# A change to a kernel

A Trainium2 kernel in raw Bass. Each change is traced through the code before it is run; then its result is given, and at the end why.

## The inputs

From the reference program:

~~~python
D_MODEL = 1024
BATCH = 1
SEQ = 512
DEPTH = 1
DEC_BATCH = 8
DEC_SEQ = 1
PAST_LEN = 4096
PAGE_SIZE = 128
MIX_WIDTH = D_MODEL
LRU_WIDTH = MIX_WIDTH // 2
LRU_HEADS = 8
LRU_HEAD_DIM = LRU_WIDTH // LRU_HEADS
CONV_WIDTH = 4
LRU_C = 8.0
MLA_WIDTH = MIX_WIDTH - LRU_WIDTH
MLA_HEADS = 8
QK_NOPE_DIM = 64
QK_ROPE_DIM = 32
QK_HEAD_DIM = QK_NOPE_DIM + QK_ROPE_DIM
V_HEAD_DIM = MLA_WIDTH // MLA_HEADS
Q_LORA_RANK = 256
KV_LORA_RANK = 128
ROPE_THETA = 10000.0
ATTN_SCALE = QK_HEAD_DIM ** -0.5
D_FF = 2816
FFN_CONV_WIDTH = 3
Q_BLOCK = 128
EPS = 1e-6
IN_COLS = 2 * LRU_WIDTH + Q_LORA_RANK + KV_LORA_RANK + QK_ROPE_DIM
IN_SPLITS = (LRU_WIDTH, 2 * LRU_WIDTH, 2 * LRU_WIDTH + Q_LORA_RANK,
             2 * LRU_WIDTH + Q_LORA_RANK + KV_LORA_RANK)
kernel_name = 'hymba_rglru_mla_convffn_adaln_step'
~~~

The reference program's inputs, by name, type and shape:

~~~text
x_prompt: float32 [1, 512, 1024]
x_sample: float32 [8, 1, 1024]
cache_kv_latent: float32 [1, 320, 128, 128]
cache_k_rope: float32 [1, 320, 128, 32]
state_lru_h: float32 [1, 8, 512]
state_lru_conv: float32 [1, 8, 3, 512]
state_ffn_conv: float32 [1, 8, 2, 5632]
page_table: int32 [8, 32]
c_prompt: float32 [1, 1024]
c_sample: float32 [8, 1024]
w_ada: float32 [1, 1024, 6144]
b_ada: float32 [1, 6144]
norm1_g: float32 [1, 1024]
w_in: float32 [1, 1024, 1440]
lru_conv_w: float32 [1, 4, 512]
lru_conv_b: float32 [1, 512]
lru_w_a: float32 [1, 8, 64, 64]
lru_b_a: float32 [1, 512]
lru_w_x: float32 [1, 8, 64, 64]
lru_b_x: float32 [1, 512]
lru_lambda: float32 [1, 512]
q_lora_norm_g: float32 [1, 256]
w_uq: float32 [1, 256, 768]
q_nope_norm_g: float32 [1, 64]
q_rope_norm_g: float32 [1, 32]
kv_lora_norm_g: float32 [1, 128]
k_rope_norm_g: float32 [1, 32]
w_ukv: float32 [1, 128, 1024]
k_nope_norm_g: float32 [1, 64]
lru_out_norm_g: float32 [1, 512]
mla_out_norm_g: float32 [1, 512]
w_o: float32 [1, 1024, 1024]
norm2_g: float32 [1, 1024]
w_up: float32 [1, 1024, 5632]
ffn_conv_w: float32 [1, 3, 5632]
ffn_conv_b: float32 [1, 5632]
w_down: float32 [1, 2816, 1024]
~~~

## The kernel

This version passes the check below. Parts that the changes do not touch are left out, as marked.

~~~python
import math
from contextlib import ExitStack
import concourse.bass as bass
from concourse import mybir
F32 = mybir.dt.float32
FR = mybir.dt.float32r
I32 = mybir.dt.int32
ALU = mybir.AluOpType
ACT = mybir.ActivationFunctionType
AX = mybir.AxisListType
RMAX = bass.bass_isa.ReduceOp.max
P = 128
D = 1024
KT = D // P
NP, NS = 512, 8
T = NP + NS
H = T // 2
LT = 4
# ... lines 19 to 98 left out
class Steps:
    def __init__(self, eng, sem):
        self.eng, self.sem, self.n, self.base = eng, sem, 0, 0
    def did(self, ins):
        ins.then_inc(self.sem, 1)
        self.n += 1
        return self.base + self.n
    def need(self, v):
        self.eng.wait_ge(self.sem, v)
    def seq(self, ins):
        self.need(self.did(ins))
    def enter(self, i, per):
        self.start, self.base, self.n, self.per = self.n, self.n + i * per, 0, per
    def leave(self, laps):
        assert self.n == self.per, (self.n, self.per)
# ... lines 114 to 123 stand in the diff
               "q2", "q3", "w11", "kv0", "kv1"])
# ... lines 125 to 131 stand in the diff
        jobs[name] = slot + 4 * used[slot]
        used[slot] += 1
    for name, slot in PREP_ORDER:
        jobs[name] = slot + 4 * used[slot]
        used[slot] += 1
    return jobs, used
J_IN, USED = number_jobs()
# ... lines 139 to 142 left out
J_ROW += [J_IN[f"r{n}"] for n in range(2, 6)]
J_COL += [J_IN[f"c{n}"] for n in range(2, 6)]
# ... lines 145 to 194 left out
def build(nc, t):
    with ExitStack() as ctx:
        def sb(name, shape, dt=F32):
            return ctx.enter_context(nc.sbuf_tensor(name, shape, dt))
# ... lines 199 to 201 left out
        def sem(name):
            return ctx.enter_context(nc.semaphore(name))
# ... lines 204 to 207 left out
        xT = sb("xT", [P, KT, T])
# ... lines 209 to 211 left out
        sq = sb("sq", [P, KT, T])
        rs = sb("rs", [P, T])
        modT = sb("modT", [P, 48, 9])
        gmod = sb("gmod", [P, KT, 9])
# ... lines 216 to 224 left out
        RW = sb("RW", [P, 12288])
        rb_at = -(-nc.sbuf_base // 32) * 32
        RB = sb("RB", [P, RB_SIZE])
        ring = RW[:, 0:8192].rearrange("p (c k n) -> p c k n", c=4, k=2)
        RA = RW[:, 8256:11328].rearrange("p (c k n) -> p c k n", c=3, k=KT)
        def C(name, w=P, rows=(0, P)):
            return cst[rows[0]:rows[1], CC[name]:CC[name] + w]
        ident, ones = C("ident"), C("ones")
# ... lines 233 to 246 left out
        XC, TI, AA, TA, GG = [RB[:, n:n + LT * T].rearrange("p (t n) -> p t n", t=LT) for n in (2092, 4172, 6252, 9040, 11120)]
# ... lines 248 to 329 left out
        hH, hL = parts_at("normed", [P, KT, T], h_at)
        actH, actL = parts_at("hidden", [P, FT, T], rb_at)
        h2 = RB[:, 2 * FF:2 * FF + KT * T].rearrange("p (k n) -> p k n", k=KT)
        h1 = RB[:, 6252:6252 + 2 * LT * T].rearrange("p (k n) -> p k n", k=KT)
        h1L = nc.alloc_sbuf_tensor_at("input_low", [P, KT, T], FR, offset=rw_at + 4 * 4096)
        wiH, wiL = parts_at("input_weights", [P, 2, KT, P], behind_at)
# ... lines 336 to 346 left out
        y_tok = [RB[:, D * n:D * n + D] for n in range(5)]
        ft_tok = sq[0:10, :, :].rearrange("p k n -> p (k n)")[:, 1536:1536 + 2 * D]
        assert 2 * FT * P <= KT * T + 1536
        def ft_width(n):
            return min(D, 2 * FF - D * n)
        ps = [ctx.enter_context(nc.psum_tensor(f"ps{i}", [P, 2, 512], F32)) for i in range(4)]
        psum_full = [sem(f"psum_full{i}") for i in range(4)]
        psum_free = [sem(f"psum_free{i}") for i in range(4)]
        def halves(j, rows=(0, P)):
            return ps[j % 4][rows[0]:rows[1], :, 0:H]
        def flat(j):
            return ps[j % 4][:, :, :].rearrange("p a b -> p (a b)")
        def two(ap):
            return ap.rearrange("p (a n) -> p a n", a=2)
        s_ident = sem("identity_in")
        s_cst = sem("other_consts_in")
        s_par = sem("params_in")
        s_x = [sem(f"x_in{h}") for h in range(2)]
        s_c = sem("conditions_in")
        s_nsum = sem("squares_added")
# ... lines 367 to 372 stand in the diff
        s_win = [sem(f"w_in_in{i}") for i in range(3)]
        s_bd = sem("gate_weights_in")
        s_bdz = sem("gate_weights_cleared")
        s_out = sem("outputs_stored")
        s_kept = sem("last_rows_stored")
        s_silu = sem("silu_c_done")
        s_sq = sem("squares_done")
        s_rs = sem("rstd_done")
        s_h = sem("normed_done")
# ... lines 382 to 447 left out
        s_wfhi = sem("first_output_weights_high")
        s_wflo = sem("first_output_weights_low")
        s_rhi = sem("recurrent_high")
        s_rlo = sem("recurrent_low")
        s_olr = sem("samples_latent_mix_in_psum")
        s_ol = sem("samples_latent_mix_done")
        s_wihi = sem("input_weights_high")
# ... lines 455 to 461 stand in the diff
        s_fst = sem("ffn_state_in")
        s_cv = sem("conv_done")
        s_ge = sem("gelu_gate_done")
        s_hid = sem("hidden_done")
        s_x2 = sem("x2_done")
        s_xcd = sem("x_conv_used")
        s_wq = sem("query_and_value_weights_in")
# ... lines 469 to 481 left out
        def full(eng, j, lap=0):
            eng.wait_ge(psum_full[j % 4], j // 4 + 1 + lap)
        def claim(eng, j, lap=0):
            if j // 4 >= 1 or not isinstance(lap, int):
                eng.wait_ge(psum_free[j % 4], j // 4 + lap)
        def free_value(j, lap=0):
            return j // 4 + 1 + lap
        def kslot(j):
            return ps[j % 3]
# ... lines 491 to 496 left out
        def bank(name):
            return ps[3][:, BANK[name], :]
# ... lines 499 to 506 left out
        def chunk_used(eng, c):
            if c % 4 == 3:
                full(eng, J_ROW[c // 4])
# ... lines 510 to 514 left out
        @block.sync
        def _(sp):
            x3 = t["x_prompt"].rearrange("b (a p) d -> p (b a) d", p=P)
            sp.dma_start(cst[:, 0:2 * P], t["consts"][:, 0:2 * P]).then_inc(s_ident, 16)
            sp.dma_start(c_tok[0:1, :], t["c_prompt"]).then_inc(s_c, 16)
            sp.dma_start(c_tok[1:9, :], t["c_sample"]).then_inc(s_c, 16)
            sp.dma_start(xs_tok, t["x_sample"].rearrange("b s d -> (b s) d")).then_inc(s_c, 16)
# ... lines 522 to 528 stand in the diff
            wi = t["w_in"].rearrange("l (k p) n -> p (l k) n", p=P)
            def w_in(n):
                m = WIN_ORDER[n]
                at, w = (0, P) if m < 11 else (NOPE, ROPE)
                if n >= 3:
                    sp.wait_ge(s_wilo, n - 2)
                sp.dma_start(RA[:, n % 3, :, at:at + w], wi[:, :, P * m:P * m + w]).then_inc(s_win[n % 3], 16)
            def x_half(h):
                sp.dma_start(x_tok[:, :, D // 2 * h:D // 2 * h + D // 2], x3[:, :, D // 2 * h:D // 2 * h + D // 2]).then_inc(s_x[h], 16)
            for c in range(8):
                if c >= 4:
                    chunk_used(sp, c - 4)
                modulation(c, c % 4, s_ada[c % 4])
# ... lines 542 to 556 stand in the diff
                for e in range(2):
                    sp.dma_start(BD[64 * e:64 * e + 64, g, :, 64 * e:64 * e + 64], w[e]).then_inc(s_bd, 16)
            def query_weights():
                sp.wait_ge(s_xcd, 1)
                sp.dma_start(WQ, t["w_uq"].rearrange("l (k p) n -> p (l k) n", p=P)).then_inc(s_wq, 16)
                sp.dma_start(wv, t["w_ukv"][0].rearrange("p (h n) -> p h n", h=HEADS)[:, :, NOPE:]).then_inc(s_wq, 16)
            for n, chunks in ((3, ()), (4, (2, 3)), (5, (4,)), (6, (5,)), (7, (6, 7)), (8, (8,)), (9, (9,)), (10, (10, 11)),
                              (11, (12,))):
                w_in(n)
                for c in chunks:
                    later_modulation(c)
                if n == 9:
                    query_weights()
            for c in range(13, 16):
                later_modulation(c)
# ... lines 572 to 574 left out
            for a in range(5):
                sp.wait_ge(psum_free[(J_LOUT[a]) % 4], free_value(J_LOUT[a]))
# ... lines 577 to 580 left out
            for a in range(5, 7):
                sp.wait_ge(psum_free[(J_LOUT[a]) % 4], free_value(J_LOUT[a]))
# ... lines 583 to 586 left out
            full(sp, J_COL[5])
# ... lines 588 to 612 left out
            def last_rows(r):
                for j in J_FT[2 * r:2 * r + 2]:
                    sp.wait_ge(psum_free[j % 4], free_value(j))
# ... lines 616 to 628 left out
            for n in range(5):
                sp.wait_ge(psum_free[(J_Y[n]) % 4], free_value(J_Y[n]))
# ... lines 631 to 637 left out
        def _(pool):
            nc.gpsimd.memset(BD[:, :, :, :], 0.0).then_inc(s_bdz, 1)
            def add_squares(first, n, squares, added):
                for k in range(1, n):
# ... lines 642 to 644 left out
                    nc.gpsimd.tensor_tensor(sq[:, first, :], sq[:, first, :], sq[:, first + k, :], ALU.add).then_inc(s_nsum, 1)
            def in_low(n):
                pool.wait_ge(s_wihi, n + 1)
                nc.gpsimd.tensor_tensor(wiL[:, n % 2, :, :], RA[:, n % 3, :, :], wiH[:, n % 2, :, :].bitcast(F32), ALU.subtract).then_inc(s_wilo, 1)
            pool.wait_ge(s_wilo, 2)
# ... lines 650 to 655 left out
            def fetch(dst, src, rows, done):
                nc.gpsimd.indirect_dma_start(dst.rearrange("p c d -> p (c d)"), None, src, bass.IndirectOffsetOnAxis(ap=rows, axis=0)).then_inc(done, 16)
# ... lines 658 to 723 left out
            with pool.Fori(0, FT // 2) as i:
                for e in range(2):
                    for g in range(2):
                        pool.wait_ge(psum_free[(up_job(2 * e + g)) % 4], free_value(up_job(2 * e + g), i))
                        nc.gpsimd.tensor_copy(UT[:, bass.ds(FT * g + 2 * i + e, 1), :], UU[e][:, g, NP:UW]).then_inc(s_ut, 1)
        @block.tensor
        def _(pe):
# ... lines 731 to 733 left out
            def both(j, lhsT, src, start, stop, rows=(0, P), lap=0):
                for h in range(2):
                    last = mm(ps[j % 4][rows[0]:rows[1], h, 0:H], lhsT, src[:, h * H:(h + 1) * H], start=start, stop=stop)
                return last
            def keep_busy(scratch, n):
                for _ in range(n):
                    mm(scratch, ones, cst[:, 0:2 * P], start=True, stop=True)
            spare = ps[3][:, 1, 0:2 * P]
# ... lines 742 to 745 left out
            last.then_inc(psum_full[J_C % 4], 1)
            def turn_x(k):
# ... lines 748 to 753 left out
                tr(flat(j)[:, NP:T], xs_tok[:, P * k:P * k + P], NS).then_inc(psum_full[j % 4], 1)
            def mod_chunk(n, q, arrived):
# ... lines 756 to 759 left out
                for kk in range(2):
                    k = 2 * q + kk
                    for g in range(4):
                        last = mm(flat(j)[32 * g:32 * g + 32, 0:256], cT[:, k, :], ring[:, q if n < 2 else q % 2, kk, 256 * g:256 * g + 256],
                                  start=(k == 0), stop=(k == KT - 1))
                last.then_inc(s_ada_used if q < 3 else psum_full[j % 4], 1)
            def later_chunk(c):
                mod_chunk(2 + c // 4, c % 4, (s_ada2[c % 2], 16 * (c // 2 + 1)))
            def mod_columns(n):
                j = J_COL[n]
                claim(pe, j)
                pe.wait_ge(psum_free[J_ROW[n] % 4], free_value(J_ROW[n]))
                for m in range(2):
                    last = tr(flat(j)[:, P * m:P * m + P], rows_of(n)[:, P * m:P * m + P], P)
                last.then_inc(psum_full[j % 4], 1)
            def norm_sum(j, n, base, first=0):
                claim(pe, j)
                for k in range(n):
                    pe.wait_ge(s_sq, base + k + 1)
                    last = both(j, ones, sq[:, first + k, :], k == 0, k == n - 1)
                last.then_inc(psum_full[j % 4], 1)
            def added_sum(j, tile, nth):
                claim(pe, j)
                pe.wait_ge(s_nsum, nth)
                both(j, ones, sq[:, tile, :], True, True).then_inc(psum_full[j % 4], 1)
            def first_chunk(n, q):
                mod_chunk(n, q, (s_ada[q], 16 * (n + 1)))
            pe.wait_ge(psum_free[J_C % 4], free_value(J_C))
            first_chunk(0, 0)
            first_chunk(0, 1)
            for k in range(4):
                turn_x(k)
            first_chunk(0, 2)
            for k in range(4, KT):
                turn_x(k)
            claim(pe, J_PAR)
            pe.wait_ge(s_par, 16 * 3)
            tr(flat(J_PAR)[:, 0:NROWS], par_rows[0:NROWS, 0, :], NROWS).then_inc(psum_full[J_PAR % 4], 1)
# ... lines 798 to 821 stand in the diff
                return last
            def w_in(n):
                m = WIN_ORDER[n]
                j = J_WIN[m]
                claim(pe, j)
                pe.wait_ge(s_wilo, n + 1)
# ... lines 828 to 836 stand in the diff
            mod_columns(2)
            w_in(5)
            later_chunk(7)
            pe.wait_ge(s_bd, 64)
            for g in range(2):
                for k in range(LT):
                    j = J_GATE[g * LT + k]
                    claim(pe, j)
                    pe.wait_ge(s_xc, k + 1)
                    both(j, BD[:, g, k, :], XC[:, k, :], True, True).then_inc(psum_full[j % 4], 1)
            claim(pe, J_GR)
            pe.wait_ge(s_cst, 16)
            pe.wait_ge(s_gdiag, 1)
            mm(flat(J_GR)[:, 0:ROPE], ones[NOPE:QK, :], gdiag, start=True, stop=True).then_inc(psum_full[J_GR % 4], 1)
            claim(pe, J_WT)
# ... lines 852 to 854 left out
            last.then_inc(psum_full[J_WT % 4], 1)
            w_in(6)
            later_chunk(8)
            later_chunk(9)
            norm_sum(J_NQ, 2, KT)
            w_in(7)
            later_chunk(10)
            mod_columns(3)
            norm_sum(J_NKV, 1, KT + 2, 2)
            w_in(8)
            later_chunk(11)
# ... lines 866 to 868 left out
            claim(pe, j)
            pe.wait_ge(s_sq, KT + 4)
            both(j, C("blk", QK, R)[:, NOPE:QK], sq[NOPE:QK, 3, :], True, True, R).then_inc(psum_full[j % 4], 1)
            w_in(9)
            later_chunk(12)
            later_chunk(13)
            def queries(a):
# ... lines 876 to 881 left out
                last.then_inc(psum_full[j % 4], 1)
            def keys_and_values(a):
# ... lines 884 to 886 left out
                mm(flat(j)[:, 512:1024], kvT[:, P * a:P * a + P], wv, start=True, stop=True).then_inc(psum_full[j % 4], 1)
# ... lines 888 to 894 left out
            last.then_inc(psum_full[J_QS % 4], 1)
# ... lines 896 to 898 left out
            both(j, C("perm", QK, R)[:, NOPE:QK], krT[NOPE:QK, :], True, True, R).then_inc(psum_full[j % 4], 1)
# ... lines 900 to 917 left out
            last.then_inc(psum_full[J_QST % 4], 1)
            def stored_rows(a):
# ... lines 920 to 923 left out
                mm(flat(j)[0:n, KV:KV + ROPE], krT[NOPE:QK, P * a:P * a + n], C("ident", QK, R)[:, NOPE:QK],
                   start=True, stop=True).then_inc(psum_full[j % 4], 1)
            def stored_columns(n, src, c0, w):
# ... lines 927 to 930 left out
                last.then_inc(psum_full[j % 4], 1)
# ... lines 932 to 934 left out
            pe.wait_ge(psum_free[J_WT % 4], free_value(J_WT))
            for h in range(HEADS):
                last = mm(flat(J_QA)[:, NS * h:NS * h + NS], keyT[0:NOPE, P * h:P * h + P], gq8[:, h, :], start=True, stop=True)
            last.then_inc(psum_full[J_QA % 4], 1)
            keys_and_values(3)
            claim(pe, J_SPREAD)
            mm(flat(J_SPREAD)[:, 0:NS * HEADS], C("spread", P, R), QRS[NOPE:QK, :, :], start=True, stop=True).then_inc(psum_full[J_SPREAD % 4], 1)
# ... lines 942 to 948 left out
            both(J_NLRU, ones, lru_sq[:, 0, :], True, True).then_inc(psum_full[J_NLRU % 4], 1)
# ... lines 950 to 1013 left out
            def spread_max(u):
                bclaim("mb", u)
                pe.wait_ge(s_am, u)
                mm(bank("mb")[:, 0:HEADS], ones[0:HEADS, :], dmax, start=True, stop=True).then_inc(is_full("mb"), 1)
# ... lines 1018 to 1092 left out
            def out_products(m, k):
# ... lines 1094 to 1096 left out
                if k == KT - 1:
                    last.then_inc(psum_full[j % 4], 1)
# ... lines 1099 to 1131 left out
            last.then_inc(psum_full[j % 4], 1)
# ... lines 1133 to 1150 left out
            both(J_N2, ones, sq[:, KT - 1, :], False, True).then_inc(psum_full[J_N2 % 4], 1)
# ... lines 1152 to 1157 left out
            last.then_inc(psum_full[j % 4], 1)
            def up_products(e, g, k):
                last = three(up_job(2 * e + g), wuH, wuL, KT * g + k, hH, hL, k, k == 0, k == KT - 1)
                if k == KT - 1:
                    last.then_inc(psum_full[up_job(2 * e + g) % 4], 1)
# ... lines 1163 to 1168 left out
            for k in range(KT):
                pe.wait_ge(s_hlo, KT + k + 1)
# ... lines 1171 to 1185 left out
            for m in range(KT):
# ... lines 1187 to 1195 left out
                last.then_inc(psum_full[j % 4], 1)
                if m % 2 == 1 and m < KT - 1:
                    pe.wait_ge(s_ut, 2 * FT)
                    for n in (m - 1, m):
# ... lines 1200 to 1203 left out
                        last.then_inc(psum_full[j % 4], 1)
            for n in range(5):
                j = J_Y[n]
                w = P if n < 4 else NS
                claim(pe, j)
                for k in range(KT):
                    if n == 0:
                        pe.wait_ge(s_x2, k + 1)
                    last = tr(flat(j)[0:w, P * k:P * k + P], xT[:, k, P * n:P * n + w], P)
                last.then_inc(psum_full[j % 4], 1)
        @block.scalar
        def _(act):
# ... lines 1216 to 1218 left out
            def rstd(j, width, rows=(0, P), lap=0, dst=None):
                full(act, j, lap)
                dst = rs[rows[0]:rows[1], :] if dst is None else dst
                A(two(dst), halves(j, rows), ACT.Ln, bias=epsc[rows[0]:rows[1], :], scale=1.0 / width).then_inc(psum_free[j % 4], 1)
                act.wait_ge(psum_free[j % 4], free_value(j, lap))
                return A(dst, dst, ACT.Exp, scale=-0.5)
# ... lines 1225 to 1229 left out
            A(gmod[:, :, :].rearrange("p k n -> p (k n)"), flat(J_C)[:, 0:72], ACT.Tanh, scale=0.5).then_inc(s_silu, 1)
            nc.scalar.preload_act_table_set("natural_log_exp_and_others")
            for k in range(KT):
                j = J_XT[k]
                act.wait_ge(psum_free[j % 4], free_value(j))
                A(sq[:, k, :], xT[:, k, :], ACT.Square).then_inc(s_sq, 1)
            def in_high(n):
                act.wait_ge(s_win[n % 3], 16 * (n // 3 + 1))
                if n >= 2:
                    full(act, J_WIN[WIN_ORDER[n - 2]])
# ... lines 1240 to 1254 stand in the diff
                in_high(n)
            def latent(m, dst):
                j = J_WIN[m]
                rows = (0, P) if m < 11 else (NOPE, QK)
                full(act, j)
                A(two(dst), halves(j, rows), ACT.Copy).then_inc(psum_free[j % 4], 1)
                act.wait_ge(psum_free[j % 4], free_value(j))
                A(sq[rows[0]:rows[1], m - 8, :], dst, ACT.Square).then_inc(s_sq, 1)
            latent(8, qlT[:, 0, 0:T])
            in_high(6)
            latent(9, qlT[:, 1, 0:T])
            act.wait_ge(s_sp, 3)
            for g, dst in ((0, TA), (1, TI)):
                for k in range(LT):
                    j = J_GATE[g * LT + k]
                    full(act, j)
                    A(two(dst[:, k, :]), halves(j), ACT.Tanh, bias=small[:, 20 + 4 * g + k:21 + 4 * g + k],
                      scale=0.5).then_inc(psum_free[j % 4], 1)
            for k in range(LT):
                act.wait_ge(psum_free[(J_GATE[k]) % 4], free_value(J_GATE[k]))
            full(act, J_WT)
            A(keyT[0:NOPE, :], flat(J_WT)[0:NOPE, :], ACT.Copy).then_inc(psum_free[J_WT % 4], 1)
            in_high(7)
            for k in range(LT):
                v = st.did(A(AA[:, k, :], TA[:, k, :], ACT.Exp, bias=small[:, 32 + k:33 + k], scale=small[:, 32 + k:33 + k]))
            st.need(v)
            for k in range(LT):
                A(TA[:, k, :], TA[:, k, :], ACT.Tanh, bias=small[:, 28 + k:29 + k], scale=small[:, 28 + k:29 + k]).then_inc(s_ta, 1)
            latent(10, kvT[:, :])
            in_high(8)
            nc.scalar.preload_act_table_set("natural_log_exp_and_others")
            rstd(J_NQ, QL, dst=sq[:, 0, :]).then_inc(s_rs, 1)
            latent(11, krT[NOPE:QK, :])
            in_high(9)
            rstd(J_NKV, KV, dst=sq[:, 1, :]).then_inc(s_rs, 1)
            act.wait_ge(s_tiny, 1)
            st.did(A(sq[:, 4:8, :], TA[:, :, :], ACT.Ln, bias=1.0))
            st.seq(A(TA[:, :, :], TA[:, :, :], ACT.Ln))
            act.sem_inc(s_lru, 1)
            def gate_branch(k):
                j = J_WIN[LT + k]
                full(act, j)
                A(two(GG[:, k, :]), halves(j), ACT.Copy).then_inc(psum_free[j % 4], 1)
            gate_branch(0)
            in_high(10)
            rstd(J_KR[0], 1, (NOPE, QK), dst=sq[NOPE:QK, 2, :]).then_inc(s_rs, 1)
            act.wait_ge(s_tiny, 2)
            A(TA[:, :, :], TA[:, :, :], ACT.Exp, scale=0.5).then_inc(s_lru, 1)
# ... lines 1303 to 1307 left out
            def prep_rstd(i, w):
# ... lines 1309 to 1311 left out
                A(r, r, ACT.Exp, scale=-0.5).then_inc(s_prs, 1)
# ... lines 1313 to 1323 left out
            def key_squares(a):
                prep_squares(J_KV[a], key_sq[a % 2], 512)
                A(vtok[:, a, :], flat(J_KV[a])[:, 512:1024], ACT.Copy).then_inc(s_vtok, 1)
# ... lines 1327 to 1330 left out
            for k in range(LT):
                act.wait_ge(psum_free[J_WIN[LT + k] % 4], free_value(J_WIN[LT + k]))
            A(GG[:, :, :], GG[:, :, :], ACT.Gelu_apprx_tanh).then_inc(s_g, 1)
            nc.scalar.preload_act_table_set("natural_log_exp_and_others")
            def stored_rows(a):
# ... lines 1336 to 1338 left out
                A(otok[0:n, a, :], flat(j)[0:n, 0:KV + ROPE], ACT.Copy).then_inc(psum_free[j % 4], 1)
            def stored_columns(n, w):
                j = J_LOUT[5 + n]
                full(act, j)
                A(lout[0:w, n, :], flat(j)[0:w, 0:LW], ACT.Copy).then_inc(psum_free[j % 4], 1)
# ... lines 1344 to 1357 left out
            rstd(J_NLRU, LW).then_inc(s_rs, 1)
# ... lines 1359 to 1361 left out
            def rstd_keys(u):
                e = (u - 1) % 2
                act.wait_ge(s_sqr, KTILES * u)
                A(ssd[e], ssd[e], ACT.Ln, bias=epsc, scale=1.0 / NOPE).then_inc(s_act2, 1)
                act.wait_ge(s_act2, u)
                A(ssd[e], ssd[e], ACT.Exp, scale=-0.5).then_inc(s_drs, 1)
            def probs(u):
                e = (u - 1) % 2
                bfree(act, "mb", u)
                A(snd[e], snd[e], ACT.Exp, scale=SCALE).then_inc(s_dp, 1)
            def latents(u, g):
# ... lines 1373 to 1375 left out
                A(turned[:, g % 3, 4 * P - n:5 * P], kflat(j)[:, 4 * P - n:5 * P], ACT.Copy).then_inc(s_tT, 1)
                A(latH[:, g % 3, 4 * P - n:4 * P], kflat(j)[:, 4 * P - n:4 * P], ACT.Copy).then_inc(key_free[j % 3], 1)
# ... lines 1378 to 1392 left out
            def mixed(u):
# ... lines 1394 to 1398 left out
                A(out[:, 1:3, :], halves_of[VD:2 * VD], ACT.Copy).then_inc(is_free("mix"), 1)
            def unit(u):
                for g in range(NG):
# ... lines 1402 to 1405 left out
                    for n in range(GT[g]):
# ... lines 1407 to 1415 left out
                        A(snd[u % 2][:, HEADS * c:HEADS * c + HEADS].rearrange("p (g h) -> p g h", g=2),
                          kslot(j)[:, :, 4 * NOPE:KWW], ACT.Copy).then_inc(key_free[j % 3], 1)
# ... lines 1418 to 1437 left out
            def recurrent_high(k):
                act.wait_ge(s_mix, LT)
                A(mixed_high[k], hT[:, k, :], ACT.Copy).then_inc(s_rhi, 1)
            def first_high(m):
                bfull(act, "pv", NS - 1)
                act.wait_ge(s_wo[m], 16)
                A(wo_high[m], woR[m], ACT.Copy).then_inc(s_wfhi, 1)
# ... lines 1445 to 1452 left out
            def out_high(m):
# ... lines 1454 to 1456 left out
                A(wo_high[m], woR[m % 3], ACT.Copy).then_inc(s_wohi, 1)
            out_high(2)
            out_high(3)
            act.wait_ge(psum_free[J_VP % 4], free_value(J_VP))
            for k in range(LT):
                A(sq[:, k, :], hT[:, LT + k, :], ACT.Square).then_inc(s_sq, 1)
            act.wait_ge(s_mix, LT)
            rstd(J_NMLA, LW).then_inc(s_rs, 1)
            for k in range(LT, KT):
                act.wait_ge(s_mix, k + 1)
                A(mixed_high[k], hT[:, k, :], ACT.Copy).then_inc(s_mhi, 1)
            def up_high(c, g, loads, before=None, lap=0):
# ... lines 1469 to 1471 left out
                A(wuH[:, KT * g:KT * g + KT, :], wup[:, c, KT * g:KT * g + KT, :], ACT.Copy).then_inc(s_whi, 1)
            for k in range(KT):
# ... lines 1474 to 1476 left out
                A(sq[:, k, :], xT[:, k, :], ACT.Square).then_inc(s_sq, 1)
# ... lines 1478 to 1482 left out
            rstd(J_N2, D).then_inc(s_rs, 1)
            for k in range(KT):
                act.wait_ge(s_hp, KT + k + 1)
                A(hH[:, k, 0:NP], h2[:, k, 0:NP], ACT.Identity, bias=modT[:, 3 * KT + k, 0:1]).then_inc(s_h, 1)
            act.wait_ge(s_pads, 2)
            def evacuate(m, i, e, g):
# ... lines 1489 to 1491 left out
                A(two(UU[e % 2][:, g, 2:UW]), halves(j), ACT.Copy).then_inc(psum_free[j % 4], 1)
            def down_high(m):
# ... lines 1494 to 1498 left out
                for a, b in PIECES:
                    A(wdH[m % 2][:, a:b, :], wdn[:, m % 2, a:b, :], ACT.Copy).then_inc(s_whi, 1)
# ... lines 1501 to 1520 left out
            for m in range(1, KT):
                down_high(m)
                if m >= 3 and m % 2 == 1:
                    if m > 3:
                        act.wait_ge(s_kept, 16 * (m - 3))
                    for n in (m - 3, m - 2):
                        j, w = J_FT[n], ft_width(n)
                        full(act, j)
                        A(ft_tok[:, D * (n % 2):D * (n % 2) + w], flat(j)[0:10, 0:w], ACT.Copy).then_inc(psum_free[j % 4], 1)
            for n in (1, 3):
                j = J_Y[n]
                full(act, j)
                A(y_tok[n], flat(j), ACT.Copy).then_inc(psum_free[j % 4], 1)
        @block.vector
        def _(dve):
            V = nc.vector
            st = Steps(dve, s_dve)
            MUL, ADD, SUB = ALU.mult, ALU.add, ALU.subtract
            def copy_out(j, dst, src, ready=None):
                full(dve, j)
                V.tensor_copy(dst, src).then_inc(psum_free[j % 4], 1)
                dve.wait_ge(psum_free[j % 4], free_value(j))
            def mod_rows(n):
# ... lines 1544 to 1550 stand in the diff
                    ins = V.tensor_tensor(modT[:, m + b:m + 8:2, :], turned[:, b, :, 0:9],
                                          pr("b_ada", m, 8)[:, b:8:2].unsqueeze(2).to_broadcast([P, 4, 9]), ADD)
                    st.did(ins) if b == 0 else ins.then_inc(psum_free[j % 4], 1)
                st.need(st.n)
            st.did(V.memset(small[:, 0:1], EPS))
            st.did(V.memset(small[:, 1:2], 0.0))
            st.did(V.memset(qscale, 1.0))
            st.did(V.memset(qlT[:, :, T:T + 24], 0.0))
            st.seq(V.memset(cT[:, :, :], 0.0))
            dve.wait_ge(s_silu, 1)
            st.seq(V.tensor_scalar(cT[:, :, 0:9], flat(J_C)[:, 0:72].rearrange("p (k n) -> p k n", n=9), 0.5, None, MUL))
            V.scalar_tensor_tensor(cT[:, :, 0:9], gmod[:, :, :], 1.0, cT[:, :, 0:9], ADD, MUL).then_inc(psum_free[J_C % 4], 1)
            def add_square(k):
                dve.wait_ge(s_sq, k + 1)
                if k > 1:
                    dve.wait_ge(s_n1, k - 1)
                V.tensor_tensor(sq[:, 0, :], sq[:, 0, :], sq[:, k, :], ADD).then_inc(s_n1, 1)
            for k in range(KT):
                j = J_XT[k]
                full(dve, j)
                V.tensor_copy(xT[:, k, :], flat(j)[:, 0:T]).then_inc(psum_free[j % 4], 1)
                if k >= 2:
                    add_square(k - 1)
# ... lines 1574 to 1612 stand in the diff
            dve.wait_ge(s_sp, 2)
            u, z, acc, z2 = small[:, 8:12], small[:, 12:16], small[:, 16:20], small[:, 40:44]
            st.seq(V.tensor_scalar(acc, u, 2.0, None, ADD))
            st.seq(V.reciprocal(acc, acc))
            st.seq(V.tensor_tensor(z, u, acc, MUL))
            st.seq(V.tensor_tensor(z2, z, z, MUL))
            st.seq(V.tensor_scalar(acc, z2, 2.0 / 17, 2.0 / 15, MUL, ADD))
            for n in range(6, -1, -1):
                st.seq(V.tensor_tensor(acc, acc, z2, MUL))
                st.seq(V.tensor_scalar(acc, acc, 2.0 / (2 * n + 1), None, ADD))
            st.seq(V.tensor_tensor(acc, acc, z, MUL))
            st.seq(V.tensor_scalar(small[:, 36:40], small[:, 36:40], 0.0, None, ALU.max))
            st.seq(V.tensor_tensor(acc, acc, small[:, 36:40], ADD))
            st.did(V.tensor_scalar(small[:, 28:32], acc, 4.0, None, MUL))
            st.did(V.tensor_scalar(small[:, 32:36], acc, -4.0, None, MUL))
            v = st.did(V.tensor_scalar(small[:, 20:24], pr("lru_b_a", 0, 4), 0.5, None, MUL))
            st.need(v)
            V.tensor_scalar(small[:, 24:28], pr("lru_b_x", 0, 4), 0.5, None, MUL).then_inc(s_sp, 1)
            full(dve, J_WIN[0])
            pads = st.did(V.memset(XX[:, :, 0:3], 0.0))
            for k in range(LT):
# ... lines 1634 to 1636 left out
                dve.wait_ge(psum_free[j % 4], free_value(j))
                if k == 0:
                    st.need(pads)
                for tap in range(4):
                    w = pr("lru_conv_w", 4 * tap + k)
                    x = XX[:, k, tap:tap + NP]
                    if tap == 0:
                        st.seq(V.tensor_scalar(XC[:, k, 0:NP], x, w, pr("lru_conv_b", k), MUL, ADD))
                    else:
                        st.seq(V.scalar_tensor_tensor(XC[:, k, 0:NP], x, w, XC[:, k, 0:NP], MUL, ADD))
                if k == 2:
                    mod_rows(2)
            dec, tmp = XC[:, :, NP:T], AA[:, :, 0:NS]
            for tap in range(4):
# ... lines 1651 to 1654 left out
                ins = V.tensor_tensor(dec, tmp, other, ADD)
# ... lines 1656 to 1665 left out
            V.tensor_scalar(row_of[:, :], page_of[:, :], 4.0, C("quarter", 1), MUL, ADD).then_inc(s_row, 1)
            dve.wait_ge(s_row, 1)
            for n in range(2):
                V.tensor_scalar(half_of[:, n, :], row_of[:, :], 2.0, float(n), MUL, ADD).then_inc(s_row, 1)
# ... lines 1670 to 1676 left out
            for k in range(LT):
                j = J_GATE[LT + k]
                dve.wait_ge(psum_free[j % 4], free_value(j))
            dve.wait_ge(s_xc, 4)
            V.scalar_tensor_tensor(TI[:, :, :], TI[:, :, :], 1.0, XC[:, :, :], ADD, MUL).then_inc(s_xcd, 1)
            dve.wait_ge(s_ta, 4)
            V.tensor_scalar(TA[:, :, :], TA[:, :, :], 1e-18, None, ALU.max).then_inc(s_tiny, 1)
            dve.wait_ge(s_rs, 2)
            for k in range(2):
                V.scalar_tensor_tensor(qlT[:, k, 0:T], qlT[:, k, 0:T], pr("q_lora_norm_g", k), sq[:, 0, :], MUL, MUL).then_inc(s_ql, 1)
            mod_columns(3)
            dve.wait_ge(s_rs, 3)
            V.scalar_tensor_tensor(kvT[:, :], kvT[:, :], pr("kv_lora_norm_g"), sq[:, 1, :], MUL, MUL).then_inc(s_kvn, 1)
            dve.wait_ge(s_lru, 1)
            V.scalar_tensor_tensor(TA[:, :, :], TA[:, :, :], LN2, sq[:, 4:8, :], ADD, SUB).then_inc(s_tiny, 1)
            mod_rows(4)
            dve.wait_ge(s_rs, 4)
            R = (NOPE, QK)
            kr = krT[NOPE:QK, :]
            V.scalar_tensor_tensor(kr, kr, pr("gk", 0, 1, R), sq[NOPE:QK, 2, :], MUL, MUL).then_inc(s_kr, 1)
# ... lines 1697 to 1710 left out
            def prep_queries(i, j, dst, heads, a, done):
# ... lines 1712 to 1719 left out
                dve.sem_inc(psum_free[j % 4], 1)
# ... lines 1721 to 1727 left out
                V.tensor_tensor(x, ta, tb, ADD).then_inc(done, 1)
# ... lines 1729 to 1736 left out
            dve.wait_ge(psum_free[j % 4], free_value(j))
            V.tensor_tensor(kr, kr, qrot[NOPE:QK, :], ADD).then_inc(s_kr, 1)
# ... lines 1739 to 1746 left out
            V.tensor_tensor(TA[:, :, NP:T], TA[:, :, NP:T], TI[:, :, NP:T], ADD).then_inc(s_lrud, 1)
# ... lines 1748 to 1753 left out
            for e in range(2):
                V.tensor_tensor(kwL[:, e, :, 0:4 * NOPE], wk2, kwH[:, e, :, 0:4 * NOPE].bitcast(F32), SUB).then_inc(s_kw, 1)
# ... lines 1756 to 1762 left out
            def key_sums(a):
                dve.wait_ge(s_psq, 6 + a)
                V.tensor_reduce(rr[a % 2][:, 0:HEADS], key_sq[a % 2].rearrange("p (h d) -> p h d", d=NOPE), AX.X, ADD).then_inc(s_prd, 1)
            def prep_keys(a):
# ... lines 1767 to 1769 left out
                V.tensor_tensor(ktok[:, a, :].rearrange("p (h d) -> p h d", d=NOPE), flat(j)[:, 0:512].rearrange("p (h d) -> p h d", d=NOPE),
                                rr[a % 2][:, 0:HEADS].unsqueeze(2).to_broadcast([P, HEADS, NOPE]), MUL).then_inc(s_ktok, 1)
                dve.wait_ge(s_ktok, a + 1)
                dve.sem_inc(psum_free[j % 4], 1)
# ... lines 1774 to 1783 left out
            dve.sem_inc(psum_free[J_QST % 4], 1)
# ... lines 1785 to 1794 left out
            for n in range(4):
                rows = slice(ROPE * n, ROPE * n + ROPE)
                ins = V.tensor_copy(QBD[rows, :, n, :], src[rows, :, :])
                st.did(ins) if n < 3 else ins.then_inc(psum_free[J_SPREAD % 4], 1)
            st.need(st.n)
            dve.wait_ge(psum_free[J_SPREAD % 4], free_value(J_SPREAD))
            dve.sem_inc(s_qbd, 1)
# ... lines 1802 to 1804 left out
            def lru_normed():
                for k in range(LT):
                    V.scalar_tensor_tensor(hT[:, k, :], GG[:, k, :], pr("lru_out_norm_g", k), rs[:, :], MUL, MUL).then_inc(s_mix, 1)
            def by_key(x):
                return x.rearrange("p (c h) -> p c h", h=HEADS)
            def scores_max(u):
# ... lines 1811 to 1815 left out
                V.tensor_tensor(snd[e], snd[e], srd[e], ADD).then_inc(s_sm, 1)
                dve.wait_ge(s_sm, 3 * u - 1)
                last = snd[e][:, HEADS * PAGES:HEADS * KTILES]
                V.tensor_scalar(last, last, C("tail", 1), None, ADD).then_inc(s_sm, 1)
# ... lines 1820 to 1826 left out
            def shift(u):
                e = (u - 1) % 2
                bfull(dve, "mb", u)
                V.tensor_tensor(by_key(snd[e]), by_key(snd[e]), bank("mb")[:, 0:HEADS].unsqueeze(1).to_broadcast([P, KTILES, HEADS]), SUB).then_inc(is_free("mb"), 1)
            def prob_sums(u):
                e = (u - 1) % 2
                dve.wait_ge(s_dp, u)
                V.tensor_reduce(pd[e], snd[e].rearrange("p (c h) -> p h c", h=HEADS), AX.X, ADD).then_inc(s_pd, 1)
# ... lines 1835 to 1838 left out
            def split_queries(u):
# ... lines 1840 to 1843 left out
                V.tensor_tensor(kwL[:, e, :, 4 * NOPE:KWW], q, kwH[:, e, :, 4 * NOPE:KWW].bitcast(F32), SUB).then_inc(s_kwq, 1)
            def row_max(u, name, blocks):
                bfull(dve, name, u)
                at = 0
                for n in blocks:
                    w, c = P * (n + 1), PPOS[n]
                    d = bank(name)[:, at + P * n:at + w]
                    V.tensor_tensor(d, d, C("mask"), ADD).then_inc(s_msk, 1)
# ... lines 1852 to 1861 left out
            def turned_probs(u, name, blocks):
                bfull(dve, name, u)
                at = 0
                for n in blocks:
                    w = P * (n + 1)
                    ins = V.tensor_copy((hpt if u < NS - 1 else hpt_last)[:, 0:n + 1, P * n:P * n + P], bank(name)[:, at:at + w].rearrange("p (a n) -> p a n", n=P))
                    st.did(ins) if n != blocks[-1] else ins.then_inc(is_free(name), 1)
                    at += w
            def unit(u):
                for g in range(NG):
                    for n in range(GT[g]):
# ... lines 1873 to 1876 left out
                        V.tensor_reduce(ssd[e][:, HEADS * c:HEADS * c + HEADS], sqd[c % 3].rearrange("p (m d) -> p m d", d=NOPE),
                                        AX.X, ADD).then_inc(s_sqr, 1)
# ... lines 1879 to 1911 left out
            dve.wait_ge(s_rs, 5)
# ... lines 1913 to 1919 left out
            def low_part(k):
                dve.wait_ge(s_mhi, k - LT + 1)
                V.tensor_tensor(mixed_low[k], hT[:, k, :], mixed_high[k].bitcast(F32), SUB).then_inc(s_mlo, 1)
            def out_low(m):
                dve.wait_ge(s_wohi, m - 1)
                V.tensor_tensor(wo_low[m], woR[m % 3], wo_high[m].bitcast(F32), SUB).then_inc(s_wolo, 1)
# ... lines 1926 to 1934 left out
            dve.wait_ge(s_rs, 6)
            for k in range(LT + 1):
                if k < LT:
                    V.scalar_tensor_tensor(hT[:, LT + k, :], hT[:, LT + k, :], pr("mla_out_norm_g", k), rs[:, :], MUL, MUL).then_inc(s_mix, 1)
                if k > 0:
                    low_part(LT + k - 1)
            def residual(j, m, gate, done, nth):
# ... lines 1942 to 1944 left out
                V.tensor_tensor(d8[:, m, :], ps[j % 4][:, 1, NP - H:H], modT[:, gate + m, 1:9], MUL).then_inc(s_d8, 1)
                v = st.did(V.scalar_tensor_tensor(xT[:, m, 0:H], b0, g, xT[:, m, 0:H], MUL, ADD))
                V.scalar_tensor_tensor(xT[:, m, H:NP], b1, g, xT[:, m, H:NP], MUL, ADD).then_inc(psum_free[j % 4], 1)
                dve.wait_ge(s_d8, nth)
                st.need(v)
                dve.wait_ge(psum_free[j % 4], free_value(j))
                V.tensor_tensor(xT[:, m, NP:T], xT[:, m, NP:T], d8[:, m, :], ADD).then_inc(done, 1)
            def up_low(c, g, nth):
                dve.wait_ge(s_whi, nth)
                V.tensor_tensor(wuL[:, KT * g:KT * g + KT, :], wup[:, c, KT * g:KT * g + KT, :],
                                wuH[:, KT * g:KT * g + KT, :].bitcast(F32), SUB).then_inc(s_wlo, 1)
# ... lines 1956 to 1964 left out
            dve.wait_ge(s_rs, 7)
            def scaled(k):
                V.scalar_tensor_tensor(h2[:, k, 0:NP], xT[:, k, 0:NP], gmod[:, k, 0:1], rs[:, 0:NP], MUL, MUL).then_inc(s_hp, 1)
            def normed_low(k):
                dve.wait_ge(s_h, KT + k + 1)
                V.scalar_tensor_tensor(hL[:, k, 0:NP], h2[:, k, 0:NP], modT[:, 3 * KT + k, 0:1], hH[:, k, 0:NP].bitcast(F32), ADD, SUB).then_inc(s_hlo, 1)
            dec = h2[:, :, NP:T]
# ... lines 1972 to 2066 left out
~~~

## The check

Each version is built for the chip and then run in the instruction-level simulator with its race detector on. The run must end, and the outputs must be finite and agree with the reference within bounds. A version can fail by a data race, a semaphore race, a deadlock, NaN or inf, wrong values, a read of memory that it has not written, or a refusal by the build. The simulator fills memory that was never written with NaN and refuses most reads of bytes that still belong to an earlier tile.

## Change 1, to the kernel above

~~~diff
--- before.py
+++ after.py
@@ -114,10 +114,10 @@
         self.n, self.base = self.start + laps * self.per, 0
 J_C = 0
 J_XT = [2, 3, 4, 6, 7, 8, 10, 11]
-J_ROW = [1, 15]
-J_N1, J_STATE, J_PAR, J_FPAR = 5, 9, 12, 14
-J_COL = [13, 16]
-HIGH_BY_ACT = (1, 3, 5)
+J_ROW = [1, 5]
+J_N1, J_STATE, J_PAR, J_FPAR = 19, 15, 12, 14
+J_COL = [16, 18]
+MOD_BLOCK = [1, 0, 2, 3, 4, 5]
 WIN_ORDER = [0, 1, 2, 3, 8, 9, 10, 11, 4, 5, 6, 7]
 IN_ORDER = (["w0", "r2", "w1", "w2", "w3", "r3", "w4", "c2", "w5"] + [f"g{n}" for n in range(8)]
             + ["gr", "wt", "w6", "r4", "nq", "w7", "c3", "nkv", "w8", "kr0", "w9", "r5", "qs", "kr1", "q0", "q1", "w10", "c4",
@@ -125,7 +125,7 @@
 PREP_ORDER = [("c5", 3), ("qst", 3), ("kv2", 1), ("qa", 3), ("kv3", 2), ("spread", 0), ("l0", 3), ("l1", 0), ("l2", 3), ("l3", 0),
               ("nlru", 1), ("l4", 3), ("l5", 0), ("l6", 3)]
 def number_jobs():
-    used, jobs, n = [J_COL[1] // 4 + 1, 4, 4, 4], {}, 1
+    used, jobs, n = [J_COL[0] // 4 + 1, J_ROW[1] // 4 + 1, J_COL[1] // 4 + 1, J_N1 // 4 + 1], {}, 1
     for name in IN_ORDER:
         slot = 3 if name[0] == "r" else n % 3
         n += name[0] != "r"
@@ -367,6 +367,7 @@
         s_ada = [sem(f"w_ada_in{i}") for i in range(4)]
         s_ada2 = [sem(f"w_ada_second_in{i}") for i in range(4)]
         s_hp = sem("h_scaled")
+        s_shift = sem("norm1_shift_known")
         s_gain = sem("norm1_gains_known")
         s_hq = sem("h_scaled_by_gpsimd")
         s_tiny = sem("mult_argument_done")
@@ -455,7 +456,6 @@
         s_wilo = sem("input_weights_low")
         s_hlo = sem("normed_low")
         s_dec2 = sem("samples_second_normed")
-        s_hha = sem("normed_high_by_scalar")
         s_n1 = sem("first_squares_added")
         s_dec = sem("samples_normed")
         s_wdn = [sem(f"w_down_in{e}") for e in range(2)]
@@ -522,7 +522,7 @@
             wa = t["w_ada"].rearrange("l (k p) n -> p (l k) n", p=P)
             def modulation(c, slot, done):
                 n, q = c // 4, c % 4
-                sp.dma_start(ring[:, slot, :, :], wa[:, 2 * q:2 * q + 2, D * n:D * n + D]).then_inc(done, 16)
+                sp.dma_start(ring[:, slot, :, :], wa[:, 2 * q:2 * q + 2, D * MOD_BLOCK[n]:D * MOD_BLOCK[n] + D]).then_inc(done, 16)
             def later_modulation(c):
                 chunk_used(sp, 4 + c if c < 2 else 6 + c)
                 modulation(8 + c, c % 2, s_ada2[c % 2])
@@ -542,15 +542,15 @@
                 if c == 1:
                     x_half(0)
                     x_half(1)
-                if c == 5:
+                if c == 6:
                     w_in(0)
-                    w_in(1)
+            w_in(1)
+            for c in range(2):
+                later_modulation(c)
             sp.dma_start(wkn[:, :].rearrange("p (h n) -> p h n", h=HEADS),
                          t["w_ukv"][0].rearrange("p (h n) -> p h n", h=HEADS)[:, :, 0:NOPE]).then_inc(s_wkn, 16)
             sp.dma_start(cst[:, 2 * P:NCONST], t["consts"][:, 2 * P:NCONST]).then_inc(s_cst, 16)
             w_in(2)
-            for c in range(2):
-                later_modulation(c)
             sp.wait_ge(s_bdz, 1)
             for g, name in enumerate(("lru_w_a", "lru_w_x")):
                 w = t[name].rearrange("l (t e) i j -> (l e) i t j", e=2)
@@ -798,24 +798,23 @@
             claim(pe, J_FPAR)
             tr(flat(J_FPAR)[:, 0:88], par_rows[0:88, 1, :], 88)
             tr(flat(J_FPAR)[:, 88:176], par_rows[0:88, 2, :], 88).then_inc(psum_full[J_FPAR % 4], 1)
-            first_chunk(0, 3)
-            claim(pe, J_N1)
-            pe.wait_ge(s_n1, KT - 1)
-            both(J_N1, ones, sq[:, 0, :], True, True).then_inc(psum_full[J_N1 % 4], 1)
-            first_chunk(1, 0)
             claim(pe, J_STATE)
             for k in range(LT):
                 tr(flat(J_STATE)[:, 24 * k:24 * k + 24], st_tok[:, P * k:P * k + P], 24)
             for k in range(LT):
                 last = tr(flat(J_STATE)[:, 96 + NS * k:96 + NS * k + NS], h0_tok[:, P * k:P * k + P], NS)
             last.then_inc(psum_full[J_STATE % 4], 1)
-            first_chunk(1, 1)
+            first_chunk(0, 3)
+            claim(pe, J_N1)
+            pe.wait_ge(s_n1, KT - 1)
+            both(J_N1, ones, sq[:, 0, :], True, True).then_inc(psum_full[J_N1 % 4], 1)
             mod_columns(0)
-            first_chunk(1, 2)
-            first_chunk(1, 3)
+            for q in range(4):
+                first_chunk(1, q)
             keep_busy(spare, 5)
             mod_columns(1)
             keep_busy(spare, 4)
+            pe.wait_ge(s_dec, 1)
             def three(j, wH, wL, m, srcH, srcL, k, first, final):
                 for n, (w, src) in enumerate(((wH, srcH), (wH, srcL), (wL, srcH))):
                     last = both(j, w[:, m, :], src[:, k, :], first and n == 0, final and n == 2)
@@ -828,9 +827,11 @@
                 for k in range(KT):
                     if n == 0:
                         pe.wait_ge(s_hlo, k + 1)
+                        if k in (4, 6):
+                            later_chunk(k // 2 - 2)
                     last = three(j, wiH[:, n % 2, :, :], wiL[:, n % 2, :, :], k, hH, h1L, k, k == 0, k == KT - 1)
                 last.then_inc(psum_full[j % 4], 1)
-            for n, chunks in ((0, (0, 1)), (1, (2,)), (2, (3,)), (3, (4, 5)), (4, (6,))):
+            for n, chunks in ((0, ()), (1, (2,)), (2, (3,)), (3, (4, 5)), (4, (6,))):
                 w_in(n)
                 for c in chunks:
                     later_chunk(c)
@@ -1240,15 +1241,12 @@
                 A(wiH[:, n % 2, :, :], RA[:, n % 3, :, :], ACT.Copy).then_inc(s_wihi, 1)
             rstd(J_N1, D).then_inc(s_rs, 1)
             in_high(0)
-            in_high(1)
-            act.wait_ge(s_gain, 1)
+            act.wait_ge(s_shift, 1)
             for k in range(KT):
                 act.wait_ge(s_hp, k + 1)
-                A(h1[:, k, 0:NP], h1[:, k, 0:NP], ACT.Identity, bias=modT[:, k, 0:1], scale=gmod[:, k, 0:1]).then_inc(s_h, 1)
-                if k in HIGH_BY_ACT:
-                    act.wait_ge(s_h, k + 1)
-                    act.wait_ge(s_dec, 1)
-                    A(hH[:, k, :], h1[:, k, :], ACT.Copy).then_inc(s_hha, 1)
+                A(hH[:, k, 0:NP], h1[:, k, 0:NP], ACT.Identity, bias=modT[:, k, 0:1]).then_inc(s_h, 1)
+                if k == 3:
+                    in_high(1)
             act.wait_ge(s_sp, 1)
             A(small[:, 8:12], small[:, 4:8], ACT.Exp, scale=-1.0).then_inc(s_sp, 1)
             for n in range(2, 6):
@@ -1544,7 +1542,7 @@
                 full(dve, J_ROW[n])
                 V.tensor_copy(rows_of(n), flat(J_ROW[n])[:, 0:256]).then_inc(psum_free[J_ROW[n] % 4], 1)
             def mod_columns(n):
-                j, m = J_COL[n], 8 * n
+                j, m = J_COL[n], 8 * MOD_BLOCK[n]
                 full(dve, j)
                 turned = flat(j)[:, 0:2 * P].rearrange("p (b g i) -> p b g i", b=2, g=4)
                 for b in range(2):
@@ -1574,39 +1572,45 @@
             add_square(KT - 1)
             copy_out(J_PAR, par[:, :], flat(J_PAR)[:, 0:NROWS])
             copy_out(J_FPAR, fpar[:, :], flat(J_FPAR)[:, 0:8 * FT])
-            mod_rows(0)
             full(dve, J_STATE)
             st.did(V.tensor_copy(stT[:, :], flat(J_STATE)[:, 0:96]))
             V.tensor_copy(h0T[:, :], flat(J_STATE)[:, 96:128]).then_inc(psum_free[J_STATE % 4], 1)
+            mod_rows(0)
             mod_columns(0)
-            dve.wait_ge(s_rs, 1)
-            for k in range(KT):
-                V.tensor_tensor(h1[:, k, 0:NP], xT[:, k, 0:NP], rs[:, 0:NP], MUL).then_inc(s_hp, 1)
-            for n in range(2):
-                dve.wait_ge(s_wihi, n + 1)
-                V.tensor_tensor(wiL[:, n, :, :], RA[:, n, :, :], wiH[:, n, :, :].bitcast(F32), SUB).then_inc(s_wilo, 1)
-            dec = h1[:, :, NP:T]
-            v = st.did(V.tensor_tensor(dec, xT[:, :, NP:T], rs[:, NP:T].unsqueeze(1).to_broadcast([P, KT, NS]), MUL))
-            mod_rows(1)
-            mod_columns(1)
-            st.need(v)
-            for n in range(2):
-                dve.wait_ge(psum_free[J_COL[n] % 4], free_value(J_COL[n]))
+            dve.wait_ge(psum_free[J_COL[0] % 4], free_value(J_COL[0]))
             V.scalar_tensor_tensor(gmod[:, :, :], modT[:, KT:2 * KT, :], 1.0,
                                    pr("norm1_g", 0, KT).unsqueeze(2).to_broadcast([P, KT, 9]), ADD, MUL).then_inc(s_gain, 1)
             dve.wait_ge(s_gain, 1)
-            st.seq(V.tensor_tensor(dec, dec, gmod[:, :, 1:9], MUL))
-            V.tensor_tensor(dec, dec, modT[:, 0:KT, 1:9], ADD).then_inc(s_dec, 1)
-            dve.wait_ge(s_dec, 1)
-            def split_normed(whole, low, base, by_act=()):
-                for k in range(KT):
-                    if k in by_act:
-                        dve.wait_ge(s_hha, by_act.index(k) + 1)
-                    else:
-                        dve.wait_ge(s_h, base + k + 1)
-                        st.seq(V.tensor_copy(hH[:, k, :], whole[:, k, :]))
-                    V.tensor_tensor(low[:, k, :], whole[:, k, :], hH[:, k, :].bitcast(F32), SUB).then_inc(s_hlo, 1)
-            split_normed(h1, h1L, 0, HIGH_BY_ACT)
+            def scaled_input(k):
+                V.scalar_tensor_tensor(h1[:, k, 0:NP], xT[:, k, 0:NP], gmod[:, k, 0:1], rs[:, 0:NP], MUL, MUL).then_inc(s_hp, 1)
+            def input_low(k):
+                dve.wait_ge(s_h, k + 1)
+                V.scalar_tensor_tensor(h1L[:, k, 0:NP], h1[:, k, 0:NP], modT[:, k, 0:1], hH[:, k, 0:NP].bitcast(F32), ADD, SUB).then_inc(s_hlo, 1)
+            def in_low(n):
+                dve.wait_ge(s_wihi, n + 1)
+                V.tensor_tensor(wiL[:, n, :, :], RA[:, n, :, :], wiH[:, n, :, :].bitcast(F32), SUB).then_inc(s_wilo, 1)
+            dve.wait_ge(s_rs, 1)
+            dec = h1[:, :, NP:T]
+            for k in range(2):
+                scaled_input(k)
+            st.seq(V.tensor_tensor(dec, xT[:, :, NP:T], rs[:, NP:T].unsqueeze(1).to_broadcast([P, KT, NS]), MUL))
+            v = st.did(V.tensor_tensor(dec, dec, gmod[:, :, 1:9], MUL))
+            for k in range(2, 4):
+                scaled_input(k)
+            mod_rows(1)
+            in_low(0)
+            mod_columns(1)
+            st.need(v)
+            dve.wait_ge(psum_free[J_COL[1] % 4], free_value(J_COL[1]))
+            dve.sem_inc(s_shift, 1)
+            st.seq(V.tensor_tensor(dec, dec, modT[:, 0:KT, 1:9], ADD))
+            st.seq(V.tensor_copy(hH[:, :, NP:T], dec))
+            V.tensor_tensor(h1L[:, :, NP:T], dec, hH[:, :, NP:T].bitcast(F32), SUB).then_inc(s_dec, 1)
+            for k in range(KT):
+                input_low(k)
+                if k + 4 < KT:
+                    scaled_input(k + 4)
+            in_low(1)
             lam = pr("lru_lambda", 0, 4)
             st.seq(V.tensor_scalar(small[:, 36:40], lam, -1.0, None, MUL))
             V.tensor_tensor(small[:, 4:8], small[:, 36:40], lam, ALU.max).then_inc(s_sp, 1)
~~~

### Trace

1. Hunks in diff order.
- Job constants: `J_ROW` [1,15]→[1,5], `J_N1` 5→19, `J_STATE` 9→15, `J_COL` [13,16]→[16,18]. `MOD_BLOCK` is new and `HIGH_BY_ACT` goes.
- `number_jobs`: the initial `used` list.
- Semaphores: `s_shift` added, `s_hha` removed.
- SP: `modulation` column block, `w_in(0)` at c==6, then `w_in(1)` and later chunks 0 and 1, then `w_in(2)`.
- PE: state turn earlier, `J_N1` moved before `mod_columns(0)`, `wait_ge(s_dec, 1)`, later chunks 0 and 1 inside `w_in(0)`.
- ACT: writes `hH` directly with bias; `in_high(1)` moved after k==3.
- DVE: `mod_columns` uses `MOD_BLOCK`; norm1 is restructured over `h1`, `hH`, `h1L`, `wiL`, `gmod`.

2. Job numbers by PSUM tile (j % 4). Tile 0: 0,4,8,12,16 gives 5 used. Tile 1: 1,5 gives 2. Tile 2: 2,6,10,14,18 gives 5. Tile 3: 3,7,11,15,19 gives 5. The new list is [16//4+1, 5//4+1, 18//4+1, 19//4+1] = [5,2,5,5]. No number is doubled or missing, so this closes.

3. PE issue order per tile. Tile 3: `J_XT` jobs 3,7,11, then STATE 15, then N1 19. Tile 0: 0,4,8,12, then COL0 16. Tile 2: 2,6,10,14, then COL1 18. Tile 1: ROW0, then ROW1. Ascending in each. The next row job, r2, goes to slot 3 as job 20 and needs `psum_free[3]` at 5, which the `Ln` in `rstd(J_N1, D)` raises.

4. Could the start deadlock? DVE order is PAR, FPAR, STATE, `mod_rows(0)`, `mod_columns(0)`; PE order is PAR, FPAR, STATE, chunk (0,3), N1, COL0. N1 claims `psum_free[3]` >= 4, raised by the DVE h0T copy, and waits `s_n1` 7, raised before PAR. ROW1 claims `psum_free[1]` >= 1, raised by `mod_rows(0)`. `later_modulation(0)` needs chunk 4 used, which is PE work that does not wait on it. No cycle.

5. Block swap. Chunks 0..3 now load columns D..2D (`MOD_BLOCK[0]` = 1), and `mod_columns(0)` writes `modT[:, 8:16]`, with bias from the same m. That is the scale used in `gmod`. `mod_columns(1)` writes `modT[:, 0:8]`, the shift. Later n keep their block. Consistent.

6. Norm on DVE and ACT. `scaled_input(0..3)` raise `s_hp` to 4. ACT waits `s_shift` and `s_hp` k+1, and writes `hH[:, k, 0:NP]`. `input_low(0)` waits `s_h` 1, then `scaled_input(4)` raises `s_hp` to 5. At k=3 DVE waits `s_h` 4 and then issues scaled 7; the last four lows need only `s_h` 5..8. ACT's `in_high(1)` between waits only for a load issued before any of this. No cycle. `gmod` is read after `dve.wait_ge(s_gain, 1)`. The h1 read in `input_low` is behind ACT's `s_hp` wait through `s_h`. (x·gmod·rs + shift) − hH is the intended low part.

7. Sample columns: `st.seq` orders the first `dec` write, `st.need(v)` the second. The add uses `modT[:, 0:KT]` after the `psum_free` wait on COL1. The `hH` copy is waited for before the subtraction. PE waits `s_dec` 1 before using columns NP:T. `s_h` and `s_hlo` both end at 8, which the second norm's `KT + k + 1` expects.

8. Ring overlap. `h1L` starts at 16384 bytes, float 4096 of RW, and spans 8*520 = 4160 floats to 8256. That covers ring slots 2 and 3, not 0 and 1, and RA begins at 8256. Chunks 6 and 7 sit in slots 2 and 3; `h1L` is written only after `mod_rows(1)` has waited for ROW1 full. Later chunks use slots 0 and 1. Closed.

9. Weights: `in_low(0)` waits `s_wihi` 1 and `in_low(1)` waits 2. PE's `w_in(n)` waits `s_wilo` n+1. Pool starts at `s_wilo` 2. The later chunks at k=4 and 6 write tile 3, while `w_in(0)` accumulates in another tile (slot 1 from `n % 3` with n=1), so the accumulation is not disturbed.

10. Scratch matmuls. `spare = ps[3][:, 1, 0:2 * P]` is tile 3, second bank, columns 0..255. Who holds that bank at `keep_busy(spare, 5)`? Formerly tile 3 held ROW1 (job 15), whose data is `flat(j)[...,0:256]`, bank 0 only. Now it holds N1, job 19. `both(J_N1, ...)` writes `ps[3][:, h, 0:260]` for h = 0 and 1, so bank 1 columns 0..259 carry the sum of squares of tokens 260..519.

11. The reader is ACT: `A(two(dst), halves(j, rows), ACT.Ln, ...)`, over both banks of ps[3]; its completion raises `psum_free[3]` to 5. Does PE wait for that before the first `keep_busy`? Its waits between N1 and the scratch matmuls are as follows.
- `mod_columns(0)`: `psum_free[0]` >= 4 (DVE, PAR) and `psum_free[1]` >= 1 (DVE, ROW0).
- Chunks (1,0..3): the weight loads `s_ada[q]` at 32 and the claim of tile 1. The loads are issued by SP behind PE's own `s_ada_used` or full ROW0.
- DVE reaches `wait_ge(s_rs, 1)` only after ROW0 and COL0, so none of those increments implies that ACT has finished.

Lines 756 to 759 of `mod_chunk` are left out; by their call they take row, quarter and arrival semaphore, and the printed arguments carry nothing from ACT.

12. Could something else order it? `mod_columns(1)` waits `psum_free[1]` >= 2, from `mod_rows(1)`, which follows DVE's `s_rs` wait. That orders only the second burst, `keep_busy(spare, 4)`. The first burst of five stands before it. So a PE write to bank 1 of ps[3] and the ACT read of the same bytes are unordered. The Trainium skill's PSUM page says two engines on one bank and quadrant at once raise a collision, and that such accesses need a semaphore guard by bank.

13. In time the load of chunk 7 probably keeps the two apart, so values would likely come out right; a detector that goes by ordering still sees the pair. The remaining fault would be seen only through that detector.

14. Weighing: numbering, waits, norm arithmetic and ring overlap all close. The one open fault is the first `keep_busy(spare, 5)` against the `Ln` of `rstd(J_N1, D)`, created by moving `J_N1` to tile 3. The missing ordering holds on every schedule, although actual overlap is only possible. The forecast is a data race in PSUM.

Verdict before the run: it fails with a data race (chance of passing: 17 in 100).

### Result

The version failed with a data race.

~~~text
PsumBankConflict: PSUM bank conflict (core 0): PE WRITE(ps3) and the earlier Activation READ(ps3) both use PSUM bank 7, partitions 0-31, and nothing orders them: the earlier instruction is Activation instruction #14 and engine PE is only synchronized with Activation instructions through #13.
Prior Instruction I-7315 : ACT Activation wait:S[psum_full3]>=5 out=[dt.float32@rs_set:[[520, 128], [1, 520]]] in=[dt.float32@ps3_set:[[1024, 128], [512, 2], [1, 260]], dt.float32@small_set:[[64, 128], [1, 1]], 0.0009765625, 0] func=ActivationFunctionType.Ln  update:S[psum_free3]++1
Current Instruction I-878 :  PE Matmult out=[dt.float32@ps3_set+512:[[1024, 128], [1, 256]]] in=[dt.float32@cst_set:[[1946, 128], [1, 256]], dt.float32@cst_set+128:[[1946, 128], [1, 128]]] start_tensor_calc=True stop_tensor_calc=True tile_size=(128, 128) tile_position=(0, 0) 
~~~

## Trying a fix

Steps 10 to 12 found this: Activation #14 is the `Ln` over both banks of `ps3`, and the PE write at `ps3_set+512` is `keep_busy(spare, 5)`. PE needs `psum_free[3]` >= 5 before that burst; a wait there also covers the second burst.

~~~diff
--- before.py
+++ after.py
@@ -812,4 +812,5 @@
             for q in range(4):
                 first_chunk(1, q)
+            pe.wait_ge(psum_free[J_N1 % 4], free_value(J_N1))
             keep_busy(spare, 5)
             mod_columns(1)
~~~

`free_value(19)` is 5, the count that the `Ln` itself brings, so every scratch write follows the read. The `Ln` needs only the N1 sum, issued earlier on PE, so no cycle arises. The next row job, r2, is number 23 and claims the same count, so no numbering moves. The remaining risk is a second fault hidden behind the first, in the reordered norm or in lines left out; the printed waits there close. Chance of passing: 82 in 100.

The patched version passed the check.

The pass confirms that waiting for the `Ln` before the first burst closes the fault; the patched version was not run on a chip. It is a cure. It gives up the overlap of that burst with the `Ln`; scratch in a bank that no pending reader uses would keep it. That r2 "claims the same count" guesses at left-out lines: row jobs are claimed, if at all, in lines 756 to 759.

## Why change 1 failed

The rule is on the PSUM page of the Trainium skill: two engines on one bank and quadrant need ordering, even between a write and a read. Before the change, `J_N1` was job 5, in `ps[1]`, and tile 3 held row job 15, read only in `[:, 0:256]` of its first bank.

The page says that hardware does not arbitrate, so an overlap on a chip raises `PSUM_COLLISION` and can corrupt the read. Whether they overlap in time was not run.

The trace in hindsight. The forecast was right, and by the true cause. Steps 10 to 12 decided it.

Step 3 is false in one number: "r2, goes to slot 3 as job 20". With `used[3]` at 5, the number is 3 + 4 * 5 = 23; the wait it quotes, `psum_free[3]` at 5, still fits, since 23 // 4 = 5. Step 1 says that `J_N1` moved before `mod_columns(0)`, but it stood before it already, right after `first_chunk(0, 3)`; what changed is that the state turn and chunks (1,0) and (1,1) no longer stand between the two.

Step 6 says that `in_high(1)` waits for "a load issued before any of this". Nothing orders it so: SP issues `w_in(1)` after the load of chunk 7, and DVE does not wait for that before `scaled_input(0)`. The load does not wait for the norm, so the conclusion stands.

Step 11 leaned partly on the left-out lines of `mod_chunk`; the message, with PE synchronized only through the instruction before the `Ln`, settles that doubt. The pass of the patched version agrees with the conclusions on numbering, norm and ring.

To carry over. When a job is renumbered into another PSUM tile, list every scratch write hard-wired to that tile, and check that each burst issued after the new job is ordered after that job's reader, by a wait of its own or through another, wherever both touch the same bank and quadrant.
